# A change to a kernel

A Trainium2 kernel in raw Bass. Each change is traced through the code before it is run; then its result is given, and at the end why.

## The inputs

From the reference program:

~~~python
D_MODEL = 2048
BATCH = 1
SEQ = 256
DEPTH = 2
DIFF_HEADS = 8
DIFF_QK_DIM = 64
DIFF_V_DIM = 128
DIFF_WIDTH = DIFF_HEADS * DIFF_V_DIM
MLA_HEADS = 8
MLA_Q_RANK = 512
MLA_KV_RANK = 512
MLA_NOPE_DIM = 128
MLA_ROPE_DIM = 64
MLA_V_DIM = 128
MLA_WIDTH = MLA_HEADS * MLA_V_DIM
MIX_WIDTH = DIFF_WIDTH + MLA_WIDTH
IN_SIZES = (
    DIFF_HEADS * 2 * DIFF_QK_DIM,
    DIFF_HEADS * 2 * DIFF_QK_DIM,
    DIFF_WIDTH,
    DIFF_WIDTH,
    MLA_Q_RANK,
    MLA_KV_RANK,
    MLA_ROPE_DIM,
    MLA_WIDTH,
)
IN_WIDTH = sum(IN_SIZES)
ROPE_THETA = 10000.0
NUM_BUCKETS = 32
MAX_DISTANCE = 128
BLOCK_Q = 128
EPS = 1e-6
NEG_INF = -1e30
DEPTH_2 = 1
N_MEM = 256
D_MIX = D_MODEL
D_CONV = 3 * D_MIX // 8
D_POOL = 3 * D_MIX // 8
D_XATT = D_MIX // 4
CONV_HEAD_DIM = 128
CONV_HEADS = D_CONV // CONV_HEAD_DIM
CONV_WIDTH = 3
POOL_WINDOWS = (2, 4, 8, 16)
POOL_GROUPS = len(POOL_WINDOWS)
POOL_GROUP_DIM = D_POOL // POOL_GROUPS
XATT_HEADS = 4
XATT_HEAD_DIM = D_XATT // XATT_HEADS
def setup_inputs(seed=0):
    out = dict(first_inputs(seed))
    for name, value in second_inputs(seed + 1).items():
        if name != "x":
            out[name + "_2"] = value
    return out
def setup_inputs(seed=0):
    import zlib
    import numpy as np
    out = dict(_drawn_inputs(seed))
    spreads = {}
    factors = {'diff_subln_g': 5.209,
     'mla_q_norm_g': 8.0,
     'mla_kv_norm_g': 8.0,
     'g_mem_2': 8.0,
     'ffn_conv_b_2': 22.634,
     'pool_scale_2': 7.294,
     'g_ffn_2': 4.304}
    for name, (base, spread) in spreads.items():
        noise = np.random.default_rng([zlib.crc32(name.encode()), seed]).standard_normal(out[name].shape)
        drawn = base * np.exp(spread * noise) if base else spread * noise
        out[name] = __import__('jax').numpy.asarray(drawn.astype(out[name].dtype))
    for name, factor in factors.items():
        out[name] = (out[name] * factor).astype(out[name].dtype)
    return out
~~~

## The kernel

This version passes the check below. Parts that the changes do not touch are left out, as marked.

~~~python
import math
from contextlib import ExitStack
import numpy as np
import concourse.bass as bass
from concourse import mybir
from concourse.alu_op_type import AluOpType as ALU
F32 = mybir.dt.float32
F32R = mybir.dt.float32r
BF16 = mybir.dt.bfloat16
I32 = mybir.dt.int32
ACT = mybir.ActivationFunctionType
AX_X = mybir.AxisListType.X
# ... lines 13 to 40 left out
D_POOL = D_CONV
D_XATT = D // 4
XHEADS = 4
X_SCALE = (D_XATT // XHEADS) ** -0.5
WINDOWS = (2, 4, 8, 16)
GROUP = D_POOL // len(WINDOWS)
CT = D_CONV // P
D_FF = ((8 * D // 3 + 255) // 256) * 256
FT = D_FF // P
TAPS = 3
UNIT = 1024
RING = 4
LEAD = 3
U_MEM = 16
U_QKV = 56
U_LAYER = U_QKV + 32 + 32 + 32
U_MIX = 14 * 4
U_OUT = 32
U_FFN = 8
N_FFN = D_FF // 256
C_MEM, C_LAYER = 2, 28
G_NORM = 0
G_MIX = G_NORM + LAYERS * KT
G_FFN = G_MIX + KT
G_Q = G_FFN + KT
G_KV = G_Q + LAYERS * 4
G_POOL = G_KV + LAYERS * 4
G_CONV = G_POOL + CT
G_MEM = G_CONV + TAPS * CT
G_SUBLN = G_MEM + KT
G_FIN = G_SUBLN + LAYERS
G_ALL = G_FIN + KT
FFN_ROWS = 2 * FT
TURNS_PRO = -2
WARM = 11
TB_PRO = TURNS_PRO
BY_PARTS = 4
MEM_UNITS = [(0, 0), (1, 0)] + [(c, k) for c in range(2) for k in range(1, 8)]
MEM_END = [MEM_UNITS.index((c, 7)) for c in range(2)]
TB_LAYER = 26
GAIN_LAYER = 12
TURN_LAYER = 20
PAIRS_OF_HEADS = HEADS // 2
DIFF_TB = [2, 3, 6, 9]
DIFF_PV = [0, 2, 5, 7]
DIFF_MAX = {1: 0, 9: 1, 25: 3}
DIFF_EXP = {3: 0, 11: 1, 19: 2, 28: 3}
DIFF_EXP_SHORT = {4: 0, 12: 1, 22: 2, 29: 3}
DIFF_MIX = {6: 0, 14: 1, 23: 2, 31: 3}
C_TURN = {13: (0, 0, 4), 14: (0, 1, 5), 20: (1, 0, 7), 21: (1, 1, 8)}
QR_TB = 10
KEY_AT, KEY_PV = 20, 4
GATE_TURN = {12: (0, 0, 12), 13: (0, 1, 13), 20: (1, 0, 14), 21: (1, 1, 15), 28: (2, 0, 16), 29: (2, 1, 17),
             36: (3, 0, 18), 37: (3, 1, 19)}
X_TB = 20
MLA_PV = 9
MLA_SCORE = {3: 0, 11: 1, 19: 2, 27: 3}
MLA_TURN = {10: 0, 18: 1, 26: 2, 30: 3}
MLA_OUT = {11: 0, 19: 1, 27: 2, 31: 3}
HEAD_LAYER, PV_LAYER = 2 * PAIRS_OF_HEADS, MLA_PV + 2 * PAIRS_OF_HEADS
QUERY_COLS, KEY_COLS = {18 + n: n for n in range(4)}, {24 + n: n for n in range(4)}
C_QUERY, C_ROPE, C_KEY, C_VALUE, C_Z, C_OUT = 9, 13, 14, 18, 20, 24
FIRST_FFN_STEPS, FFN_STEPS, SEVEN_STEPS = 13, 7, 12
X_SCORE = [41, 44, 47, 50]
X_TURN, X_OUT = [u + 3 for u in X_SCORE], [u + 4 for u in X_SCORE]
POOL_SUMS = [50, 54, 57]
POOL_OUT = [55, 59, 60]
MIX_TILES = [6, 8, 10, 12, 14, 16, 0, 2, 4, 24, 26, 18, 20, 22]
# ... lines 109 to 115 stand in the diff
    for chunk, items in enumerate(DOWN_PAIRS):
        for item in items:
            if isinstance(item, list):
                units += [("rows", k, 2 * chunk + half) for half in range(2) for k in item]
            else:
                units += [(f"seven{part}", item, chunk) for part in range(4)]
    return units
DOWN = down_units()
U_DOWN = len(DOWN)
DOWN_END = [max(j for j, unit in enumerate(DOWN) if unit[0] == "rows" and unit[2] == c) for c in range(4)]
SEVEN_END = [max(j for j, unit in enumerate(DOWN) if unit[0] == "seven3" and unit[2] == chunk) for chunk in range(2)]
DOWN_TAIL = U_DOWN - 4
LAST_RESTS = U_DOWN - 7
DOWN_SQUARES = (8, 8)
# ... lines 130 to 135 stand in the diff
    units = [("cols", k, g) for g in range(4) for k in range(4)]
    for third, items in enumerate(QKV_ITEMS, 1):
        for item in items:
            if isinstance(item, list):
                units += [("rows", k, 2 * third + half) for half in range(2) for k in item]
            else:
                units += [(f"seven{part}", item, third) for part in range(4)]
    return units
QKV = qkv_units()
QKV_RING = 6
QKV_ROWS = [j for j, unit in enumerate(QKV) if unit[0] in ("rows", "cols")]
QKV_COLS = [4 * g for g in range(4)]
QKV_SEVENS = [j for j, unit in enumerate(QKV) if unit[0] == "seven0"]
QKV_BEGIN = [0, 8] + [min(j for j in QKV_ROWS if QKV[j][0] == "rows" and QKV[j][2] == c) for c in range(2, 6)]
QKV_END = [7, 15] + [max(j for j in QKV_ROWS if QKV[j][0] == "rows" and QKV[j][2] == c) for c in range(2, 6)]
QKV_FIRST_SEVEN = [min(j for j in QKV_SEVENS if QKV[j][2] == third) for third in (1, 2)]
QKV_LAST_SEVEN = [max(j for j in QKV_SEVENS if QKV[j][2] == third) for third in (1, 2)]
QKV_TURNED = 8
QKV_SLOT = [(j + (2 if j >= QKV_TURNED else 0)) % QKV_RING for j in range(U_QKV)]
QKV_LAST_IN_SLOT = [max((i for i in range(j) if QKV_SLOT[i] == QKV_SLOT[j]), default=-1) for j in range(U_QKV)]
assert len(QKV) == U_QKV and len(QKV_ROWS) % RING == 0 and QKV_SLOT[-RING:] == list(range(RING))
UNSTAGED = (U_QKV - len(QKV_ROWS)) // RING
def qkv_ahead(u):
    first = {0: [3], 1: [4], 2: [5], 3: [6], 4: [7], 5: [8], 6: [9], 7: [10], 8: [11, 12], 9: [13, 14]}
    last = {U_QKV - 5: [], U_QKV - 4: [], U_QKV - 3: [U_QKV], U_QKV - 2: [U_QKV + 1], U_QKV - 1: [U_QKV + 2]}
    return first.get(u, last.get(u, [u + QKV_RING - 1]))
def sevens_until(j):
    return sum(first <= j for first in SEVEN_FIRST)
def prepared_at(u):
    ahead = {0: [3], 1: [4], 2: [5], 3: [6, 7], 4: [8, 9], LAST_RESTS: [U_DOWN - 2, U_DOWN - 1]}.get(u, [u + 5])
    return [j for j in ahead if j < U_DOWN]
POOL_PIECES = [[(0, 0, 128), (1, 0, 64)], [(1, 64, 64), (2, 0, 128)],
               [(3, 0, 128), (4, 0, 64)], [(4, 64, 64), (5, 0, 128)]]
N_PIECES = sum(len(pieces) for pieces in POOL_PIECES)
def lam_init(layer):
    return 0.8 - 0.6 * math.exp(-0.3 * layer)
def shape_constants():
    ident = np.eye(P, dtype=np.float32)
    j = np.arange(SEQ + P)
    dist = j - (P - 1)
    n = np.maximum(dist, 0)
    half = BUCKETS // 2
    large = half + (np.log(np.maximum(n, 1) / half) / math.log(MAX_DIST / half) * half + 1e-9).astype(np.int64)
    bucket = np.where(n < half, n, np.minimum(large, BUCKETS - 1))
    onehot = ((bucket[None, :] == np.arange(BUCKETS)[:, None]) & (dist >= 0)[None, :]).astype(np.float32)
    future = np.broadcast_to(np.where(dist < 0, NEG, 0.0), (HEADS, SEQ + P)).astype(np.float32)
    q, k = np.arange(P)[:, None], np.arange(P)[None, :]
    causal = np.concatenate([np.zeros((P, P)), np.where(q - k >= 0, 0.0, NEG)], axis=1).astype(np.float32)
    inv = (1.0 / (THETA ** (np.arange(0, ROPE, 2, dtype=np.float32) / ROPE))).astype(np.float32)
    ang = np.arange(SEQ, dtype=np.float32)[:, None] * inv[None, :]
    rope = np.concatenate([np.cos(ang), np.sin(ang)], axis=1)
    window = np.repeat(np.array(WINDOWS), GROUP).reshape(CT, P).T
    count = np.minimum(np.arange(16)[None, None, :] + 1, window[:, :, None])
    pool = np.concatenate([1.0 / window, (window[:, :, None] / count).reshape(P, -1)], axis=1)
    return {
        "c_ident": ident, "c_onehot": onehot,
        "c_future": np.ascontiguousarray(future), "c_causal": causal,
        "c_rope": np.ascontiguousarray(rope.astype(np.float32)),
        "c_pool": np.ascontiguousarray(pool.astype(np.float32)),
    }
def build(nc, dram, out):
    k_tiled = lambda w: w.rearrange("l (k p) n -> p (l k) n", p=P)
    w_in, w_uq, w_ukv, w_out = (k_tiled(dram[n]) for n in ("w_in", "w_uq", "w_ukv", "w_out"))
    w_kv2, w_in2, w_out2, w_up2, w_down2 = (
        k_tiled(dram[n]) for n in ("w_kv_2", "w_in_2", "w_out_2", "w_up_2", "w_down_2"))
    by_token = lambda a: a.rearrange("b (t p) d -> p (b t) d", p=P)
    bias_dram = nc.dram_tensor("bias_by_distance", [HEADS, SEQ + P], F32, kind="Internal").ap()
    kv_dram = nc.dram_tensor("mem_kv", [P, T, 2 * D_XATT], F32, kind="Internal").ap()
    bias_rows = bass.AP(tensor=bias_dram.tensor, offset=0, ap=[[1, P], [SEQ + P, HEADS], [1, SEQ]])
    ctx = ExitStack()
    with ctx:
# ... lines 207 to 217 left out
        pair_stage = sb("pair_stage", [P, 2, 2, UNIT], F32, down)
# ... lines 219 to 244 left out
        hi_ready = sem("hi_ready")
        lo_ready = sem("lo_ready")
# ... lines 247 to 261 left out
        mix_loaded, gfin_loaded, stored = sem("mix_loaded"), sem("gfin_loaded"), sem("stored")
# ... lines 263 to 289 left out
        sums_ready, first_copied, seven_free = sem("sums_ready"), sem("first_copied"), sem("seven_free")
        qkv_pair_staged = [sem("qkv_pair_staged0"), sem("qkv_pair_staged1")]
        qkv_sums_ready, mixed_ready = sem("qkv_sums_ready"), sem("mixed_ready")
# ... lines 293 to 309 left out
        again = lambda ap, n: ap.unsqueeze(1).broadcast_to([ap.shape[0], n, ap.shape[1]])
# ... lines 311 to 340 left out
        def product_rows(pe, base, j, lhs, k0, nk, n, pair, first, last, before_tile1=None):
# ... lines 342 to 445 left out
        def rsqrt(step, dve, y, s, n, mean_of, done=None):
# ... lines 447 to 455 left out
            last = dve.scalar_tensor_tensor(out=y, in0=t, scalar=0.5625, in1=y, op0=ALU.add, op1=ALU.mult)
# ... lines 457 to 467 left out
        def x_rstd(step, dve, squares, done=None):
# ... lines 469 to 471 left out
        def square_x(step, act, c, tiles=range(T)):
# ... lines 473 to 487 left out
        query_scale = b1("query_scale", [P, T])
        rope = b1("rope", [P, T, ROPE])
        subln_l = b1("subln_l", [P, 1])
        qrT = b1("qrT", [P, HEADS // 2, SEQ])
        krT = b1("krT", [P, SEQ])
        s = b1("s", [P, 6 * SEQ])
        pT = b1("pT", [P, 2, 3 * P])
        lam_l = b1("lam_l", [P, 1])
        neg_max = b1("neg_max", [P, 8])
        row_sum = b1("row_sum", [P, 8])
        inv_sum = b1("inv_sum", [P, 8])
        mix_f = b1("mix_f", [P, 4])
        sumsq_c = b1("sumsq_c", [P, 4])
        rstd_c = b1("rstd_c", [P, 4])
        dots = b1("dots", [P, 2 * LAYERS])
        qkv_hi = mT[:, 0:4, :, :].rearrange("p k h t -> p (k h t)").rearrange("p (s n) -> p s n", n=UNIT)
        qkv_lo = mT[:, 4:8, :, :].rearrange("p k h t -> p (k h t)").rearrange("p (s n) -> p s n", n=UNIT)
        qkv_pair = lambda n: kvb[:, n % 2, :].rearrange("p (a n) -> p a n", a=2)
        mix_whole, mix_four = qb[:, 1, 0:512], qb[:, 1, 512:1024]
        flat_qa = qa[:, :, :].rearrange("p a n -> p (a n)")
        diff_pair = lambda g: flat_qa[:, g * 512:(g + 1) * 512].rearrange("p (h t) -> p h t", h=2)
        diff_query = lambda h: flat_qa[:, h * SEQ:(h + 1) * SEQ]
        diff_output_of = lambda h, t: flat_qa[:, h * SEQ + t * DV:h * SEQ + (t + 1) * DV]
        query_pair = lambda n: qb[:, n % 2, n // 2 * 512:(n // 2 + 1) * 512].rearrange("p (h t) -> p h t", h=2)
        key_pair = lambda n: kvb[:, 0, n * 512:(n + 1) * 512].rearrange("p (h t) -> p h t", h=2)
        query_of, key_of = (lambda h: query_pair(h // 2)[:, h % 2, :]), (lambda h: key_pair(h // 2)[:, h % 2, :])
        value_of = lambda h, t: kvb[:, 1, t * WIDTH + h * DV:t * WIDTH + (h + 1) * DV]
        output_of = lambda h, t: kvb[:, 0, h * SEQ + t * DV:h * SEQ + (t + 1) * DV]
        rope_rows = lambda t: qb[:, t, WIDTH:WIDTH + HEADS * ROPE]
        qr = kz[:, :, 0:HEADS * ROPE]
        kr = kz[:, :, 512:512 + ROPE]
        kr_tmp = kz[:, :, 576:576 + ROPE // 2]
        kr2 = kz[:, :, 640:640 + 2 * ROPE]
        q_tmp = kz[:, :, 512:640].rearrange("p a (h e) -> p a h e", e=ROPE // 2)
        key_sum = qb[:, 0, 2 * RANK:2 * RANK + SEQ]
        key_fold = qb[:, 1, 2 * RANK:2 * RANK + ROPE]
        mem = kz
        raw_T = kz[:, :, :].rearrange("p a n -> p (a n)").rearrange("p (k t) -> p k t", t=SEQ)
        warm = turn_f32[:, 0, 0:P]
        mem_kv1 = qa
        lam_raw = kvb[:, 1, 0:LAYERS * 4 * DQ].rearrange("p (l j d) -> p l j d", l=LAYERS, j=4)
        onehot = kvb[0:BUCKETS, 1, 640:1024]
        table = kvb[0:BUCKETS, 1, 1024:1032]
        future = kvb[0:HEADS, 1, 1032:1416]
        bias_e = kvb[0:HEADS, 1, 1416:1800]
        dot_tmp = kvb[:, 1, 1800:1864]
        block1.close()
        block2 = ExitStack()
        b2 = lambda name, shape, dt=F32: sb(name, shape, dt, block2)
        half2 = b2("half2", [P, 2, SEQ])
        sum2 = b2("sum2", [P, 2, SEQ])
        rb2 = b2("rb2", [P, T, P])
        rstd_mid = b2("rstd_mid", [P, T])
        rbc2 = b2("rbc2", [P, SEQ])
        zT = b2("zT", [P, 28, SEQ])
        mkv = b2("mkv", [P, T, 2 * D_XATT])
        mkT = b2("mkT", [P, XHEADS, SEQ])
        pool_w = b2("pool_w", [P, N_PIECES, GROUP])
        pool_c = b2("pool_c", [P, CT + CT * 16])
        pool_f = b2("pool_f", [P, 2, SEQ])
        xe = b2("xe", [P, 2, T, SEQ])
        xpT = b2("xpT", [P, T, SEQ])
        xmax = b2("xmax", [P, XHEADS, T])
        xsum = b2("xsum", [P, XHEADS, T])
        xinv = b2("xinv", [P, XHEADS, T])
        block2.close()
        mixing.close()
        late = ExitStack()
        late_T = sb("late_T", [P, LATE, 2, 4 * P], F32R, late)
        late.close()
        ffn_tmp = sb("ffn_tmp", [P, 4, 2, SEQ])
        half3, sum3, gate, value = (ffn_tmp[:, i, :, :] for i in range(4))
        gfin = pair_stage[:, 1, :, :].rearrange("p a n -> p (a n)")
        rb3 = turn_f32[:, 1, 0:T * P].rearrange("p (t k) -> p t k", t=T)
        rbc3 = turn_f32[:, 1, T * P:T * P + SEQ]
        act_T = sb("act_T", [P, FT, 2, SEQ], F32R)
        seven_T = sb("seven_T", [P, SEVEN, 2, 3 * P], F32R)
        taps = sb("taps", [P, TAPS + 1, 2, 2])
        first_f, inner_f = (turn_f32[:, k, :] for k in range(2))
        outer_f = first_f
        m_first, m_fifth, m_sixth, m_seventh = (aux[:, i, :] for i in range(4))
        P2 = 2 * P
        last_f, sumsq_part = m_fifth[:, 0:P2], sumsq_m2[:, 0:1]
        U2 = U_MEM + LAYERS * U_LAYER
        U3 = U2 + U_MIX + U_OUT
        U4 = U3 + N_FFN * U_FFN
        PAIRS2 = (C_MEM + LAYERS * C_LAYER) // 2
        PAIRS3 = PAIRS2 + (14 + 4) // 2
        PAIRS4 = PAIRS3 + N_FFN
        TB2 = TB_PRO + LAYERS * TB_LAYER
        TB3 = TB2 + 2 + 2 + 6
        GAIN2 = TURNS_PRO + LAYERS * GAIN_LAYER
        GAIN3 = GAIN2 + 2 + 6
        TURN2 = TURNS_PRO + LAYERS * TURN_LAYER
        TURN3 = TURN2 + 2 + 6
        SQ_PRO = 8
        def crossed(k, c, side):
            return bass.AP(tensor=dram["w_down_2"].tensor, offset=k * P * D + c * 512,
                           ap=[[D, P], [P * D + side * 512, 2], [1, 512]])
        def down_slot(j):
            s = j % DOWN_RING
            if s < RING:
                return w_hi[:, s, :], w_lo[:, s, :]
            return down_hi[:, s - RING, :], down_lo[:, s - RING, :]
        def down_parts(j):
            kind = DOWN[j][0]
            hi, lo = down_slot(j)
            if kind == "rows":
                return stage[:, DOWN_ROWS.index(j) % RING, :], hi, lo
            pair = pair_stage[:, (sevens_until(j) - 1) % 2, :, :]
            by_part = lambda ap: ap.rearrange("p (k n) -> p k n", n=512)
            if kind == "seven0":
                return pair[:, 0, :], hi, lo
            if kind == "seven1":
                return pair[:, 1, 512:UNIT], hi[:, 0:512], lo[:, 0:512]
            return pair[:, :, 0:512] if kind == "seven2" else pair[:, :, 512:UNIT], by_part(hi), by_part(lo)
        def round_down(act, j):
            kind, n = DOWN[j][0], sevens_until(j) - 1
            if kind == "rows":
                r = DOWN_ROWS.index(j)
                act.wait_ge(staged[r % RING], 16 * (U4 // RING - LAYERS * UNSTAGED + r // RING + 1))
            if kind == "seven0":
                act.wait_ge(pair_staged[n % 2], 32 * (n // 2 + 1))
            if kind == "seven2":
                act.wait_ge(sums_ready, 2 * n + 1)
            if kind == "seven3":
                act.wait_ge(sums_ready, 2 * n + 2)
            act.wait_ge(unit_used, U4 + max(0, j - DOWN_RING + 1))
            src, hi, _ = down_parts(j)
            act.activation(hi, src, ACT.Copy).then_inc(hi_ready, 1)
        def rest_down(step, dve, j):
            dve.wait_ge(hi_ready, U4 + (j + 1))
            src, hi, lo = down_parts(j)
            dve.tensor_tensor(lo, src, hi.bitcast(F32), ALU.subtract).then_inc(lo_ready, 1)
            if DOWN[j][0] == "seven1":
# ... lines 623 to 630 stand in the diff
        def crossed_in(layer, k, c, side):
            return bass.AP(tensor=dram["w_in"].tensor, offset=(layer * KT + k) * P * IN_WIDTH + c * 512,
                           ap=[[IN_WIDTH, P], [P * IN_WIDTH + side * 512, 2], [1, 512]])
        def qkv_slot(j):
            s = QKV_SLOT[j]
            if s < RING:
                return w_hi[:, s, :], w_lo[:, s, :]
            return qkv_hi[:, s - RING, :], qkv_lo[:, s - RING, :]
        def qkv_nth(j):
            return sum(first <= j for first in QKV_SEVENS) - 1
        def qkv_parts(j):
            kind = QKV[j][0]
            hi, lo = qkv_slot(j)
            if kind in ("rows", "cols"):
                return stage[:, QKV_ROWS.index(j) % RING, :], hi, lo
            pair = qkv_pair(qkv_nth(j))
            by_part = lambda ap: ap.rearrange("p (k n) -> p k n", n=512)
            if kind == "seven0":
                return pair[:, 0, :], hi, lo
            if kind == "seven1":
                return pair[:, 1, 512:UNIT], hi[:, 0:512], lo[:, 0:512]
            return pair[:, :, 0:512] if kind == "seven2" else pair[:, :, 512:UNIT], by_part(hi), by_part(lo)
        def qkv_part(c, t):
            third, half = divmod(c, 2)
            return kz[:, t, (third - 1) * WIDTH + half * 512:(third - 1) * WIDTH + (half + 1) * 512]
        def round_qkv(act, layer, j):
            base = U_MEM + layer * U_LAYER
            kind, n = QKV[j][0], layer * len(QKV_SEVENS) + qkv_nth(j)
            if kind in ("rows", "cols"):
                r = QKV_ROWS.index(j)
                act.wait_ge(staged[r % RING], 16 * (base // RING - layer * UNSTAGED + r // RING + 1))
            if kind == "seven0":
                act.wait_ge(qkv_pair_staged[n % 2], 32 * (n // 2 + 1))
            if kind == "seven2":
                act.wait_ge(qkv_sums_ready, 2 * n + 1)
            if kind == "seven3":
                act.wait_ge(qkv_sums_ready, 2 * n + 2)
            act.wait_ge(unit_used, base + (QKV_LAST_IN_SLOT[j] + 1))
            src, hi, _ = qkv_parts(j)
            act.activation(hi, src, ACT.Copy).then_inc(hi_ready, 1)
        def rest_qkv(step, dve, layer, j):
            base = U_MEM + layer * U_LAYER
            dve.wait_ge(hi_ready, base + (j + 1))
            src, hi, lo = qkv_parts(j)
            dve.tensor_tensor(lo, src, hi.bitcast(F32), ALU.subtract).then_inc(lo_ready, 1)
            if QKV[j][0] == "seven1":
                n = layer * len(QKV_SEVENS) + qkv_nth(j)
# ... lines 678 to 685 stand in the diff
        with nc.Block() as block:
            @block.sync
            def _(sp):
                sp.dma_start(stage[:, 0, 0:512], w_kv2[:, 0, 0:512]).then_inc(first_loaded, 16)
                sp.dma_start(raw_T[:, 0:2, :], dram["mem_T"][:, 0:2, :]).then_inc(mem_loaded[0], 16)
                sp.dma_start(stage[:, 0, 512:UNIT], w_kv2[:, 1, 0:512]).then_inc(staged[0], 16)
                for j in range(1, U_MEM):
                    c, g = MEM_UNITS[j]
                    if c == 0:
                        sp.dma_start(raw_T[:, 2 * g:2 * g + 2, :], dram["mem_T"][:, 2 * g:2 * g + 2, :])\
                          .then_inc(mem_loaded[g], 16)
                    load(sp, 0, j, w_kv2[:, 2 * g:2 * g + 2, c * 512:(c + 1) * 512], 512)
                    if j >= 8:
                        g = j - 8
                        sp.wait_ge(mem_lo, 2 * g + 2)
                        sp.dma_start(raw_T[:, 2 * g:2 * g + 2, :], dram["x_T"][:, 2 * g:2 * g + 2, :])\
                          .then_inc(x_turned[g], 16)
                for layer in range(LAYERS):
                    base = layer * U_LAYER + U_MEM
                    def rows(w, tiles, i, nk, c0, n=512):
                        return w[:, bass.ds(layer * tiles + nk * i, nk), c0 if not isinstance(c0, int)
                                 else slice(c0, c0 + n)]
                    def load_qkv_rows(r):
                        _, i, c = QKV[QKV_ROWS[r]]
                        sp.wait_ge(lo_ready, base + (QKV_ROWS[r - RING] + 1 if r >= RING else r - RING + 1))
                        if r < 16:
                            src, n = w_in[:, layer * KT + 4 * i:layer * KT + 4 * i + 4, c * 256:(c + 1) * 256], 256
                        else:
                            src, n = w_in[:, layer * KT + 2 * i:layer * KT + 2 * i + 2, c * 512:(c + 1) * 512], 512
                        sp.dma_start(stage[:, r % RING, :].rearrange("p (k n) -> p k n", n=n), src)\
                          .then_inc(staged[r % RING], 16)
                    def load_qkv_pair(n):
                        _, i, third = QKV[QKV_SEVENS[n]]
                        if n >= 2:
                            sp.wait_ge(lo_ready, base + (QKV_SEVENS[n - 2] + 4))
                        elif layer == 0:
                            sp.wait_ge(bias_out, 16)
                            sp.wait_ge(dots_ready, 1)
                        else:
                            sp.wait_ge(unit_used, base - 16)
                        for part, src in enumerate((crossed_in(layer, 2 * i, 2 * third, 1),
                                                    crossed_in(layer, 2 * i, 2 * third + 1, -1))):
                            sp.dma_start(qkv_pair(n)[:, part, :].rearrange("p (k n) -> p k n", n=512), src)\
                              .then_inc(qkv_pair_staged[n % 2], 16)
                    for r, j in enumerate(QKV_ROWS):
                        load_qkv_rows(r)
                        if layer == 0 and 4 <= r < 8:
                            cols = slice((r - 4) * 512, (r - 3) * 512)
                            sp.dma_start(x[:, :, cols], by_token(dram["x"])[:, :, cols]).then_inc(x_loaded[r - 4], 16)
                        if r == 10:
                            load_qkv_pair(0)
                        for n, first in enumerate(QKV_SEVENS[:-1]):
                            if first + 4 == j:
                                load_qkv_pair(n + 1)
                    for c in range(2):
                        for i in range(8):
                            load(sp, base, U_QKV + 8 * c + i, rows(w_in, KT, i, 2, COL_CQ + c * 512), 512,
                                 QKV_ROWS[i - RING] if c == 0 and i < RING else None)
                    for i in range(2):
                        load(sp, base, U_QKV + 16 + i, rows(w_in, KT, i, 8, COL_KR, ROPE), ROPE)
                    for n in range(4):
                        load(sp, base, U_QKV + 18 + n, rows(w_uq, 4, 0, 4, n * 256, 256), 256)
                    for i in range(2):
                        load(sp, base, U_QKV + 22 + i, rows(w_uq, 4, i, 2, WIDTH), 512)
                    for n in range(4):
                        load(sp, base, U_QKV + 24 + n, rows(w_ukv, 4, 0, 4, n * 256, 256), 256)
                    for c in range(2):
                        for i in range(2):
                            load(sp, base, U_QKV + 28 + 2 * c + i, rows(w_ukv, 4, i, 2, WIDTH + c * 512), 512)
# ... lines 755 to 778 left out
                def load_row_unit(r):
                    j = DOWN_ROWS[r]
                    _, i, c = DOWN[j]
# ... lines 782 to 784 left out
                def load_pair(n):
                    _, i, chunk = DOWN[SEVEN_FIRST[n]]
                    if n < 2:
                        sp.wait_ge(unit_used, U4)
                    else:
                        sp.wait_ge(lo_ready, U4 + (SEVEN_FIRST[n - 2] + 4))
                    for part, src in enumerate((crossed(2 * i, 2 * chunk, 1), crossed(2 * i, 2 * chunk + 1, -1))):
                        sp.dma_start(pair_stage[:, n % 2, part, :].rearrange("p (k n) -> p k n", n=512), src)\
                          .then_inc(pair_staged[n % 2], 16)
                for r, j in enumerate(DOWN_ROWS):
# ... lines 795 to 797 left out
                    for n, first in enumerate(SEVEN_FIRST[1:], 1):
                        follows_pair = first == SEVEN_FIRST[n - 1] + 4
                        if j == (SEVEN_FIRST[n - 1] - 1 if follows_pair else SEVEN_FIRST[n - 1] + 4):
# ... lines 801 to 808 left out
            def _(pool):
# ... lines 810 to 831 left out
                for layer in range(LAYERS):
# ... lines 833 to 838 left out
                    for t in range(T):
                        cos, sin = rope[:, t, 0:h2], rope[:, t, h2:ROPE]
                        dst, tmp = kr2[:, t, :].rearrange("p (a e) -> p a e", a=2), kr_tmp[:, t, :]
                        step(pool.tensor_tensor(dst, again(kr[:, t, :], 2), by_head(cos, 2, 2), ALU.mult))
                        step(pool.tensor_tensor(tmp, kr[:, t, h2:ROPE], sin, ALU.mult))
                        step(pool.tensor_tensor(dst[:, :, 0:h2], dst[:, :, 0:h2], again(tmp, 2), ALU.subtract))
                        step(pool.tensor_tensor(tmp, kr[:, t, 0:h2], sin, ALU.mult))
                        step(pool.tensor_tensor(dst[:, :, h2:ROPE], dst[:, :, h2:ROPE], again(tmp, 2), ALU.add))
                    evacuated(pool, pairs, C_ROPE)
                    for t in range(T):
# ... lines 849 to 858 left out
                        last = pool.tensor_tensor(dst[:, :, :, h2:ROPE], dst[:, :, :, h2:ROPE], q_tmp, ALU.add)
# ... lines 860 to 877 left out
                pool.wait_ge(lo_ready, U4 + (SEVEN_FIRST[-2] + 4))
                pool.dma_start(gfin[:, :], dram["g_final_2"].partition_broadcast(P)).then_inc(gfin_loaded, 16)
            @block.tensor
            def _(pe):
# ... lines 882 to 1258 left out
                        if i < 3:
                            pe.wait_ge(conv_lo, i + 1)
                        elif i < 5:
                            pe.wait_ge(xo_lo, 2 * (i - 2))
                        else:
                            pe.wait_ge(pool_lo, i - 4)
                    product_rows(pe, U2, U_MIX + u, mT, 2 * OUT_PAIRS[i], 2, 512, c % 2, i == 0, i == 7)
                    if U_MIX + u in POOL_OUT:
                        pool_matmul(POOL_OUT.index(U_MIX + u))
                    if c > 0 and i in (2, 3):
                        if c == 1 and i == 2:
                            pe.wait_ge(pool_scaled, CT // 2)
                        evacuated(pe, PAIRS2, 14 + c - 1)
                        turn(pe, TB2 + 4 + 2 * (c - 1) + i - 2, x_block(c - 1, i - 2))
                def ffn_turn(turn_):
                    first = isinstance(turn_, int)
                    for half in range(2):
                        banks_free(pe, turn_ + PAIRS3, half)
                        for i in range(4):
                            if first and half == 0 and i in (0, 3):
                                pe.wait_ge(turn_lo, GAIN3 + (2 if i else 0))
                            product_cols(pe, turn_ * U_FFN + U3, 4 * half + i, 4 * i, half, i == 0, i == 3)
                            if first and half == 0 and i in (0, 1):
                                x_last_chunk(TB3, PAIRS3, i)
                            if first and half == 1 and i == 0:
                                spread_rstd(rb3, 2)
                ffn_turn(0)
                with pe.Fori(1, N_FFN) as turn_:
                    ffn_turn(turn_)
                def passes(o, a, j, part, start=False, stop=False):
                    hi, lo = (ap[:, part * 512:(part + 1) * 512] for ap in down_slot(j))
                    pe.matmul(o, a(0), hi, start=start, stop=False)
                    pe.matmul(o, a(0), lo, start=False, stop=False)
                    return pe.matmul(o, a(1), hi, start=False, stop=stop)
                def product_down(j, first, last):
                    _, i, c = DOWN[j]
                    pe.wait_ge(lo_ready, U4 + (j + 1))
                    for k in range(2):
                        for t in range(T):
                            mm = passes(acc[:, 2 * (c % 2) + t, :], lambda h: act_T[:, 2 * i + k, h, t * P:(t + 1) * P], j, k,
                                        first and k == 0, last and k == 1)
                    mm.then_inc(unit_used, 1)
                def product_seven(j, first, last):
                    _, i, _ = DOWN[j]
                    near = lambda k, t: lambda h: act_T[:, 2 * i + k, h, t * P:(t + 1) * P]
                    if i < SEVEN:
                        mixed = lambda n: lambda h: seven_T[:, i, h, n * P:(n + 1) * P]
                        a_third = near(0, 1)
                    else:
                        pe.wait_ge(late_mixed, i - SEVEN + 1)
                        mixed = lambda n: lambda h: late_T[:, i - SEVEN, h, n * P:(n + 1) * P]
                        a_third = mixed(3)
                    pe.wait_ge(lo_ready, U4 + (j + 1))
                    passes(m_first, near(0, 0), j, 0, first, last)
                    passes(acc[:, 2, :], mixed(2), j, 1).then_inc(unit_used, 1)
                    pe.wait_ge(lo_ready, U4 + (j + 2))
                    passes(acc[:, 0, :], near(1, 0), j + 1, 0).then_inc(unit_used, 1)
                    pe.wait_ge(lo_ready, U4 + (j + 3))
                    passes(m_fifth, mixed(0), j + 2, 0, first, last)
                    passes(m_seventh, a_third, j + 2, 1, first, last).then_inc(unit_used, 1)
                    pe.wait_ge(lo_ready, U4 + (j + 4))
                    passes(m_sixth, mixed(1), j + 3, 0, first, last)
                    passes(acc[:, 1, :], near(1, 1), j + 3, 1).then_inc(unit_used, 1)
                for j, (kind, i, c) in enumerate(DOWN[:DOWN_TAIL]):
                    if c == 0:
                        pe.wait_ge(act_ready, i + 1)
                    if kind == "rows":
                        first = j == min(r for r in DOWN_ROWS if DOWN[r][2] == c)
                        if first:
# ... lines 1328 to 1336 stand in the diff
                        i = DOWN[j][1]
                        pe.wait_ge(lo_ready, U4 + (j + 1))
                        hi, lo = (ap.rearrange("p (k n) -> p k n", n=512) for ap in down_slot(j))
                        a_part = lambda k, h: act_T[:, 2 * i + k, h, t * P:(t + 1) * P]
                        if (t, j) == (T - 1, U_DOWN - 1):
                            break
                        for k in range(2):
                            pe.matmul(o, a_part(k, 0), hi[:, k, :], start=False, stop=False)
                            pe.matmul(o, a_part(k, 0), lo[:, k, :], start=False, stop=False)
                            mm = pe.matmul(o, a_part(k, 1), hi[:, k, :], start=False, stop=(i, k) == (FT // 2 - 1, 1))
                    if t == 0:
                        mm.then_inc(last_product[t], 1)
                for part, o in enumerate((acc[:, 3, 0:P2], last_f)):
                    cols = slice(part * P2, (part + 1) * P2)
                    if part == 1:
                        pe.wait_ge(seven_free, 2)
                    for k in range(2):
                        pe.matmul(o, a_part(k, 0), hi[:, k, cols], start=(part, k) == (1, 0), stop=False)
                        pe.matmul(o, a_part(k, 0), lo[:, k, cols], start=False, stop=False)
                        mm = pe.matmul(o, a_part(k, 1), hi[:, k, cols], start=False, stop=k == 1)
                    mm.then_inc(last_product[T - 1], 1)
            @block.scalar
            def _(act):
                act.dma_start(par[:, 0:G_ALL], dram["par"]).then_inc(par_loaded, 16)
                def round_raw(g, dst, first_gain, loaded, done):
                    act.wait_ge(loaded[g], 16)
                    for k in range(2 * g, 2 * g + 2):
                        act.activation(dst[:, k, 0, :], raw_T[:, k, :], ACT.Copy,
                                       scale=par[:, first_gain + k:first_gain + k + 1]).then_inc(done, 1)
                def round_mem(g):
                    round_raw(g, mT, G_MEM, mem_loaded, mem_hi)
                act.wait_ge(first_loaded, 16)
                act.activation(w_hi[:, 0, 0:512], stage[:, 0, 0:512], ACT.Copy).then_inc(first_hi, 1)
                act.wait_ge(par_loaded, 16)
                round_mem(0)
                act.wait_ge(staged[0], 16)
                act.activation(w_hi[:, 0, 512:UNIT], stage[:, 0, 512:UNIT], ACT.Copy).then_inc(hi_ready, 1)
                round_unit(act, 0, 1)
                round_mem(1)
                round_unit(act, 0, 2)
                m_step = Steps(act, m_squared)
                for j in range(U_MEM):
                    if j < 6:
                        round_mem(2 + j)
                    round_unit(act, 0, j + LEAD)
                    if j >= 8:
                        round_raw(j - 8, xT, G_NORM, x_turned, x_hi)
                    if j == 7:
                        act.wait_ge(dots_ready, 1)
                        act.activation(dots[:, :], dots[:, :], ACT.Exp).then_inc(exp_dots, 1)
                    if j == 10:
                        multiplied(act, 0, MEM_END[0])
                        for t in range(T):
                            ins = act.activation(mem_kv1[:, t, 0:512], acc[:, t, :], ACT.Copy)
                        ins.then_inc(acc_free[0], 1)
                x_first = Steps(act, x_squared)
                for layer in range(LAYERS):
                    quads = layer * (U_LAYER // RING) + U_MEM // RING
                    pairs = layer * (C_LAYER // 2) + C_MEM // 2
                    tb0 = layer * TB_LAYER + TB_PRO
                    pv0 = layer * PV_LAYER
                    head0 = layer * HEAD_LAYER
                    c_step = Steps(act, c_squared, layer * 4)
                    o_step = Steps(act, o_squared, layer * (2 * HEADS))
                    x_step = Steps(act, x_squared, layer * SQ_PRO + SQ_PRO)
                    def rounded(j):
                        if j + LEAD in (U_QKV + 16, U_QKV + 17):
                            round_key_unit(act, quads, j + LEAD, (layer + 1) * UNSTAGED)
# ... lines 1405 to 1682 left out
                for j in range(LAST_RESTS + 1):
# ... lines 1684 to 1689 left out
                    if j - 1 in SEVEN_END:
# ... lines 1691 to 1716 left out
            def _(dve):
# ... lines 1718 to 1785 left out
                for layer in range(LAYERS):
# ... lines 1787 to 1825 left out
                    def mla_max(p):
                        dve.wait_ge(scores_ready, head0 + (PAIRS_OF_HEADS + p + 1))
                        two = lambda ap: ap.rearrange("p (m k) -> p m k", m=2)
                        dve.scalar_tensor_tensor(out=two(s[:, 0:2 * SEQ]), in0=aux[:, 1:3, 0:SEQ],
                                                 scalar=query_scale[:, 1:2], in1=again(causal[:, :], 2),
                                                 op0=ALU.mult, op1=ALU.add)
                        step(dve.scalar_tensor_tensor(out=two(s[:, 2 * SEQ:3 * SEQ]), in0=aux[:, 1:3, SEQ:SEQ + P],
                                                      scalar=query_scale[:, 0:1], in1=again(causal[:, P:2 * P], 2),
# ... lines 1834 to 1983 left out
                def conv_taps(y, u, tap, done=None):
# ... lines 1985 to 1988 left out
                    for d in (1, 2):
                        last = dve.scalar_tensor_tensor(out=y[:, d:SEQ], in0=u[:, 0:SEQ - d], scalar=tap[2 - d],
# ... lines 1991 to 2036 left out
                def mix_chunk(n):
# ... lines 2038 to 2041 left out
                    if N_QUERY <= n < N_POOL:
                        dve.tensor_tensor(pair, sum2[:, :, :], again(rbc2[:, :], 2), ALU.mult)\
                           .then_inc(queries_ready, 1)
                        dve.wait_ge(queries_ready, n - N_QUERY + 1)
                    elif n >= 3:
                        step(dve.tensor_tensor(pair, sum2[:, :, :], again(rbc2[:, :], 2), ALU.mult))
                    if 3 <= n < 6:
                        c_pair = zT[:, tile_ - 6:tile_ - 4, :]
                        step(dve.tensor_tensor(c_pair, c_pair, again(rbc2[:, :], 2), ALU.mult))
# ... lines 2051 to 2124 left out
                def ffn_sums(turn_, back, half):
# ... lines 2126 to 2130 left out
                    dve.tensor_tensor(sum3, sum3, again(rbc3[:, :], 2), ALU.mult).then_inc(sum_ready, 1)
                def ffn_conv(turn_, back, half, done=None):
                    y = value if half else gate
                    dve.wait_ge(tap2_done, turn_ * 2 + (half + 1 - 2 * back))
                    for d in (1, 2):
                        for k in range(2):
                            last = dve.scalar_tensor_tensor(out=y[:, k, d:SEQ], in0=sum3[:, k, 0:SEQ - d],
# ... lines 2138 to 2194 left out
                with dve.Fori(1, 1 + SEVEN) as turn_:
# ... lines 2196 to 2198 left out
                steps0 += (1 + SEVEN) * (SEVEN_STEPS - FFN_STEPS)
                with dve.Fori(1 + SEVEN, N_FFN) as turn_:
# ... lines 2201 to 2204 left out
                def apply_gain(c, tiles=range(T)):
                    cols = slice(c * 512, (c + 1) * 512)
                    dve.wait_ge(x_squared, SQ_PRO * (3 + LAYERS) + 2 * (c + 1))
                    for t in tiles:
                        ins = dve.tensor_tensor(x[:, t, cols], x[:, t, cols], gfin[:, cols], ALU.mult)
# ... lines 2210 to 2237 left out
                def mix_late(n):
                    i = SEVEN + n
# ... lines 2240 to 2252 left out
                for j in range(LAST_RESTS + 1):
# ... lines 2254 to 2266 left out
                    if j - 1 in SEVEN_END:
                        add_sevens(SEVEN_END.index(j - 1), False)
                    if j - 2 in SEVEN_END:
                        add_sevens(SEVEN_END.index(j - 2), True)
# ... lines 2271 to 2278 left out
                for t in range(T):
# ... lines 2280 to 2295 left out
                    def scale_last():
                        dve.scalar_tensor_tensor(out=x[:, t, last], in0=x[:, t, last],
                                                 scalar=rstd[:, t:t + 1], in1=gfin[:, last], op0=ALU.mult, op1=ALU.mult)\
                           .then_inc(final_last[t], 1)
                    if t == 0:
                        scale_last()
                        dve.scalar_tensor_tensor(out=x[:, t, third], in0=x[:, t, third], scalar=rstd[:, t:t + 1],
                                                 in1=gfin[:, third], op0=ALU.mult, op1=ALU.mult).then_inc(final_last[t], 1)
# ... lines 2304 to 2334 left out
~~~

## The check

Each version is built for the chip and then run in the instruction-level simulator with its race detector on. The run must end, and the outputs must be finite and agree with the reference within bounds. A version can fail by a data race, a semaphore race, a deadlock, NaN or inf, wrong values, a read of memory that it has not written, or a refusal by the build. The simulator fills memory that was never written with NaN and refuses most reads of bytes that still belong to an earlier tile.

## Change 1, to the kernel above

~~~diff
--- before.py
+++ after.py
@@ -109,7 +109,7 @@
 N_QUERY, N_POOL = 9, 11
 OUT_PAIRS = [0, 1, 2, 6, 7, 3, 4, 5]
 SEVEN, LATE = 7, 2
-DOWN_PAIRS = [[[9, 10, 11], 0, [12], 1, [13], 2, [14], 3, [15], 4, [16], 5, [17], 6, [18], 7, [8, 19, 20, 21]],
+DOWN_PAIRS = [[[9, 10, 11], 0, [12], 1, [13], 2, [14], 3, [15], 4, [16], 5, [17], 6, [18], 7, 8, [19, 20, 21]],
               [[9, 10], 0, [11], 1, [12], 2, [13], 3, [14], 4, [15], 5, [16], 6, [17], 7, 8, [18, 19, 20, 21]]]
 def down_units():
     units = []
@@ -130,6 +130,7 @@
 DOWN_ROWS = [j for j, unit in enumerate(DOWN) if unit[0] == "rows"]
 SEVEN_FIRST = [j for j, unit in enumerate(DOWN) if unit[0] == "seven0"]
 DOWN_RING = 6
+SECOND_FIRST = min(j for j in SEVEN_FIRST if DOWN[j][2] == 1)
 QKV_ITEMS = 2 * [[[2, 3, 4], 0, [5], 1, [6, 7]]]
 QKV_MIXED = 2
 def qkv_units():
@@ -623,8 +624,8 @@
                 pair = pair_stage[:, (sevens_until(j) - 1) % 2, :, :]
                 b11, b22, b12, b21 = pair[:, 0, 0:512], pair[:, 0, 512:UNIT], pair[:, 1, 0:512], pair[:, 1, 512:UNIT]
                 dve.wait_ge(lo_ready, U4 + (j + 1))
-                step(dve.tensor_tensor(b11, b11, b12, ALU.add))
-                dve.tensor_tensor(b12, b12, b22, ALU.add).then_inc(sums_ready, 1)
+                dve.tensor_tensor(pair[:, :, 0:512], pair[:, 0, :].rearrange("p (a n) -> p a n", a=2), again(b12, 2),
+                                  ALU.add).then_inc(sums_ready, 1)
                 dve.wait_ge(sums_ready, 2 * sevens_until(j) - 1)
                 step(dve.tensor_tensor(b22, b11, b22, ALU.add))
                 dve.tensor_tensor(b21, b22, b21, ALU.add).then_inc(sums_ready, 1)
@@ -678,8 +679,8 @@
                 pair = qkv_pair(n)
                 b11, b22, b12, b21 = pair[:, 0, 0:512], pair[:, 0, 512:UNIT], pair[:, 1, 0:512], pair[:, 1, 512:UNIT]
                 dve.wait_ge(lo_ready, base + (j + 1))
-                step(dve.tensor_tensor(b11, b11, b12, ALU.add))
-                dve.tensor_tensor(b12, b12, b22, ALU.add).then_inc(qkv_sums_ready, 1)
+                dve.tensor_tensor(pair[:, :, 0:512], pair[:, 0, :].rearrange("p (a n) -> p a n", a=2), again(b12, 2),
+                                  ALU.add).then_inc(qkv_sums_ready, 1)
                 dve.wait_ge(qkv_sums_ready, 2 * n + 1)
                 step(dve.tensor_tensor(b22, b11, b22, ALU.add))
                 dve.tensor_tensor(b21, b22, b21, ALU.add).then_inc(qkv_sums_ready, 1)
@@ -1328,9 +1329,9 @@
                             banks_free(pe, PAIRS4, c)
                         product_down(j, first, j == DOWN_END[c])
                     if kind == "seven0":
-                        if j == SEVEN_FIRST[SEVEN + LATE - 1]:
+                        if j == SECOND_FIRST:
                             pe.wait_ge(seven_free, 1)
-                        product_seven(j, j in (SEVEN_FIRST[0], SEVEN_FIRST[SEVEN + LATE - 1]), j + 3 == SEVEN_END[c])
+                        product_seven(j, j in (SEVEN_FIRST[0], SECOND_FIRST), j + 3 == SEVEN_END[c])
                 for t in range(T):
                     o = acc[:, 2 + t, :]
                     for j in range(DOWN_TAIL, U_DOWN):
~~~

### Trace

1. The hunks in order.
 - Hunk A: `DOWN_PAIRS[0]` ends `7, 8, [19, 20, 21]` instead of `7, [8, 19, 20, 21]`. It changes `DOWN`, `U_DOWN`, `DOWN_ROWS`, `SEVEN_FIRST`, `SEVEN_END`, `DOWN_END` and everything indexed by them, such as the halves of `pair_stage`.
 - Hunk B: new constant `SECOND_FIRST`.
 - Hunk C: in `rest_down`, two adds become one add over `pair[:, :, 0:512]`, with one `sums_ready` increment and one `step` fewer.
 - Hunk D: the same in `rest_qkv` over `qkv_pair(n)` (in `kvb`), with `qkv_sums_ready`.
 - Hunk E: the tensor queue compares with `SECOND_FIRST` for the `seven_free` wait and for the first flag.

2. Counts for hunk A. Chunk 0 had 3 + 7 + 4 = 14 row pairs, 28 units, plus 8 sevens, 32 units: 60. It now has 13 row pairs, 26 units, plus 9 sevens, 36 units: 62. Chunk 1 stays at 2 + 7 + 4 = 13 row pairs, 26 units, plus 9 sevens, 36 units: 62. `U_DOWN` goes from 122 to 124, the rows from 54 to 52, and the sevens from 17 to 18. `DOWN_TAIL` is still the last four units, rows 18 to 21 of c = 3, so the tail loop sees the same kinds.

3. Hunks B and E. Before, `SEVEN_FIRST[SEVEN + LATE - 1]` is index 8, the first seven of chunk 1, because chunk 0 owned indices 0 to 7. Now chunk 0 owns 0 to 8 and chunk 1 begins at 9. `SECOND_FIRST` takes the minimum over units with third field 1; for a seven unit that field is the chunk, so it is index 9. The start flag of `m_first`, `m_fifth`, `m_sixth` and `m_seventh` falls on indices 0 and 9. The stop flag `j + 3 == SEVEN_END[c]` falls on indices 8 and 17. The PSUM groups open and close properly.

4. Does the new seven in chunk 0 accumulate into banks already opened? Passes of `product_seven` into `acc[:, 0..2, :]` use start False. The rows [9, 10, 11] of both halves precede every seven and open `acc` 0 to 3, and rows 19 to 21 follow it, so `DOWN_END[0]` and `DOWN_END[1]` still lie after unit i = 8. This holds.

5. Loading pairs on the sync queue. For n = 8, `first == SEVEN_FIRST[7] + 4` is true, so the trigger is row unit `SEVEN_FIRST[7] - 1`, which is (18, half 1). For n = 7 the trigger is `SEVEN_FIRST[6] + 4`, row (18, half 0). For n = 9 it is `SEVEN_FIRST[8] + 4`, row (19, half 0). All are row units, so every pair is loaded, in order. `load_pair(8)` waits for `SEVEN_FIRST[6] + 4` rests, which lie before it. No cycle shows here.

6. The late operand: i = 8 in chunk 0 needs `pe.wait_ge(late_mixed, 2)`. Whether the vector queue runs `mix_late(1)` before it must wait on that product is decided in left-out lines (2240 to 2266). That stays open and is not guessed at.

7. Hunk C arithmetic. The in0 operand is `pair[:, 0, :]` viewed as (b11, b22), in1 is b12 twice, and the output is (`pair[:, 0, 0:512]`, `pair[:, 1, 0:512]`), that is (b11, b12). Row a = 0 gives b11 + b12; row a = 1 gives b22 + b12. Could the write to b12 spoil a later read? Row 0 reads b12 and writes only b11; row 1 reads b12[i] and b22[i] and then writes b12[i], with the same index. The Trainium skill's vector page says fp32 `tensor_tensor` runs 1x with no 2-port mode, so the stream is ascending. The values are right, all operands start on partition 0, and shapes are [P, 2, 512] throughout.

8. Ordering in hunk C. `dve.wait_ge(lo_ready, U4 + (j + 1))` covers the rests that read b11, b22 and b21. The hi reads by scalar are covered by `hi_ready`. The next add follows `dve.wait_ge(sums_ready, 2 * sevens_until(j) - 1)`, and the increment for it sits on the merged add. `sums_ready` still rises twice per seven, so scalar's waits 2n + 1 and 2n + 2 fit. The lost `step` only removes a chained count; fixed step constants such as `FFN_STEPS` serve Fori bodies, where these helpers are not printed. Hunk D is the same with `qkv_sums_ready`, n counted across layers.

9. Who else uses `pair_stage` by parity? `gfin = pair_stage[:, 1, :, :]` occupies half 1. It is written by `pool.dma_start(gfin[:, :], ...)` after `pool.wait_ge(lo_ready, U4 + (SEVEN_FIRST[-2] + 4))`.
 - Before: 17 sevens, last index 16 in half 0; `SEVEN_FIRST[-2]` is index 15, the last user of half 1. The wait was exact.
 - Now: 18 sevens, last index 17. 17 % 2 = 1, so the last seven uses half 1. `SEVEN_FIRST[-2]` is index 16, in half 0.

10. Following half 1 to the end. `load_pair(17)` waits only for `SEVEN_FIRST[15] + 4` rests, then writes `pair_stage[:, 1, ...]` by two DMAs. Scalar's `round_down` for units `SEVEN_FIRST[17]` to +3 reads half 1 after `pair_staged[1]` reaches 32 * 9. `rest_down` reads and also rewrites it with the sums. The pool DMA is released when `lo_ready` reaches U4 + `SEVEN_FIRST[16] + 4`, and `SEVEN_FIRST[17]` equals that unit number because 8 follows 7 directly in chunk 1. So gfin is released exactly when unit seven0 of index 17 has not had its rest. Does anything else hold the DMA? The two printed pool lines stand together, with no wait on `pair_staged` or on the rests of index 17. Nothing orders the gfin write against load 17, against scalar's four roundings, or against the vector sums.

11. Consequences: the `g_final_2` bytes can replace weights of index 17, or sums can overwrite gfin. Wrong values would follow, but the unordered accesses come first under a race detector.

12. Weighing. Hunks B to E trace clean, and the loads in A stay regular. The flipped parity leaves the gfin DMA writing `pair_stage` half 1 while seven 17 owns it, on every schedule. The `late_mixed` placement is only a possible hang on unseen lines. The forecast is a data race on `pair_stage[:, 1]`.

Verdict before the run: it fails with a data race (chance of passing: 4 in 100).

### Result

The version failed with a data race.

~~~text
RaceCondition: Single-core race (core 0)
WRITE(sb_pair_stage) without proper synchronization with prior op READ(sb_pair_stage) which is DVE instruction #1882, but this WRITE is only synchronized with DVE instructions through #1881. The current op is SDMA packets on SWDGE queue 0 (qPoolDynamic) engines 0,1,2,3,4,5,6,7,8,9,10,11,12,13,14,15 (#22 on engine 0).
Prior Instruction I-14790 : DVE TensorTensor wait:S[hi_ready]>=697 out=[dt.float32r@sb_down_lo_set:[[2048, 128], [1, 1024]]] in=[dt.float32@sb_pair_stage_set+2048:[[4096, 128], [1, 1024]], dt.float32@sb_down_hi_set:[[2048, 128], [1, 1024]]] op=AluOpType.subtract  update:S[lo_ready]++1
Current Instruction I-1229 :  PL DMACopy wait:S[lo_ready]>=696 out=[dt.float32@sb_pair_stage_set+2048:[[4096, 128], [1, 2048]]] in=[dt.float32@g_final_2_set:[[0, 128], [1, 2048]]] queue=qPoolDynamic mode=Copy oob_is_err=True cce_op=AluOpType.bypass single_packet=False ant_dge_precooked=False  update:S[gfin_loaded]+=16
~~~

## Trying a fix

Steps 9 and 10 found this fault. The message's DMACopy is the `gfin` load, released at `lo_ready` 696, which is U4 + `SEVEN_FIRST[16]` + 4 = 584 + 112. The TensorTensor is the `seven0` rest of index 17, after `hi_ready` 697, reading half 1 at offset 2048.

~~~diff
--- before.py
+++ after.py
@@ -559,5 +559,5 @@
         ffn_tmp = sb("ffn_tmp", [P, 4, 2, SEQ])
         half3, sum3, gate, value = (ffn_tmp[:, i, :, :] for i in range(4))
-        gfin = pair_stage[:, 1, :, :].rearrange("p a n -> p (a n)")
+        gfin = pair_stage[:, len(SEVEN_FIRST) % 2, :, :].rearrange("p a n -> p (a n)")
         rb3 = turn_f32[:, 1, 0:T * P].rearrange("p (t k) -> p t k", t=T)
         rbc3 = turn_f32[:, 1, T * P:T * P + SEQ]
~~~

With 18 sevens `gfin` takes half 0, whose last user is index 16. The existing wait covers its four rests, and through them its roundings, sums and loads, while index 17 keeps half 1. Waiting for index 17 instead could hang if a left-out gain needs `gfin_loaded` sooner; this keeps the release point. The run passed chunk 0, so the `late_mixed` hang looks excluded. A left-out late use of half 0, or wrong values, remains a small risk. Chance of passing: 86 in 100.

The patched version passed the check.

The pass confirms that `gfin` in half 0 is ordered by the existing wait on `lo_ready`, and that no hang shows in the simulator. The patch cures the fault and keeps every hunk of the change and the release point; the patched version was not run on a chip. The parity expression follows the number of sevens. The hang weighed for the other repair, a wait for index 17, rests on left-out lines and was not tested. No hunk was run alone.

## Why change 1 failed

The deciding rule is the code's own: before a new tenant is written into a half of `pair_stage`, its wait must cover the last user of that half. In the passing kernel the last seven was index 16 in half 0, and `SEVEN_FIRST[-2]` was index 15, the last user of half 1, so the same wait sufficed. A chip is exposed too: the Trainium skill's DMA page gives completion semaphores as the ordering for transfers, and the wait printed here does not hold this write behind index 17.

The trace in hindsight. The forecast was right. Steps 9 and 10 decided it, and they hold. Step 12 says too much in "on every schedule": the order is missing on every schedule, but a `gfin` write that comes late could still land after index 17 is done with half 1. The message names the vector read; the missing order against load 17, scalar's roundings and the sums follows from the printed lines but is not in the message. Step 6 rested on left-out lines for `late_mixed`; the patched version keeps that order, so the possible hang is settled in the simulator. Its pass also agrees with the merged adds of steps 7 and 8 and the flags of step 3, though none of them was tested alone.

To carry over. When a change alters how many items rotate through a two-half buffer, recompute which half the last items use, and check that each later tenant's fixed half and negative-index wait, such as `SEVEN_FIRST[-2]`, still name the last user of that half.
